# FFN down-projection spread over four PSUM banks, and a new split of the final normalisation's tiles between Vector and GpSimd

A Trainium2 kernel in raw Bass, reviewed for correctness before it was run.

## The reference

~~~python
import math
import jax, jax.numpy as jnp
from jax import lax
import numpy as np
D_MODEL = 2048
BATCH = 1
SEQ = 512
DEPTH = 1
MEM_LEN = 256
N_HEADS_A = 8
N_KV_A = 2
HEAD_DIM_A = 128
ATTN_WIDTH = N_HEADS_A * HEAD_DIM_A
KV_WIDTH = N_KV_A * HEAD_DIM_A
IDX_HEADS = 16
IDX_DIM = 64
TOPK_MAX = 256
BLOCK_Q = 128
REL_BUCKETS = 32
REL_MAX_DIST = 128
SSM_WIDTH = D_MODEL // 4
SSM_GROUP = 16
SSM_GROUPS = SSM_WIDTH // SSM_GROUP
SSM_STATE = 64
X_HEADS = 4
X_HEAD_DIM = 128
X_WIDTH = X_HEADS * X_HEAD_DIM
D_FF = (11 * D_MODEL) // 4
CONV_WIDTH = 3
EPS = 1e-6
IN_SPLITS = (ATTN_WIDTH, KV_WIDTH, KV_WIDTH, IDX_HEADS * IDX_DIM, IDX_DIM, IDX_HEADS, SSM_WIDTH, D_MODEL, D_MODEL)
IN_COLS = sum(IN_SPLITS)
kernel_name = "hybrid_dsa_s5_gated_block"
def rms_norm(x, g):
    xf = x.astype(jnp.float32)
    y = xf * lax.rsqrt(jnp.mean(xf * xf, axis=-1, keepdims=True) + EPS)
    return (y * g.astype(jnp.float32)).astype(x.dtype)
def t5_bucket(n):
    n = jnp.maximum(n, 0)
    max_exact = REL_BUCKETS // 2
    nf = jnp.maximum(n, 1).astype(jnp.float32)
    large = max_exact + (jnp.log(nf / max_exact) / math.log(REL_MAX_DIST / max_exact)
                         * (REL_BUCKETS - max_exact)).astype(jnp.int32)
    large = jnp.minimum(large, REL_BUCKETS - 1)
    return jnp.where(n < max_exact, n, large)
def sparse_attention(q, k, v, qi, ki, wi, rel_bias):
    B, S = q.shape[0], q.shape[1]
    nb = S // BLOCK_Q
    k_sel = min(TOPK_MAX, S // 4)
    grp = N_HEADS_A // N_KV_A
    scale = HEAD_DIM_A ** -0.5
    neg = jnp.finfo(jnp.float32).min
    key_pos = jnp.arange(S, dtype=jnp.int32)
    def to_blocks(a):
        return jnp.moveaxis(a.reshape((B, nb, BLOCK_Q) + a.shape[2:]), 1, 0)
    starts = jnp.arange(nb, dtype=jnp.int32) * BLOCK_Q
    def one_block(args):
        qb, qib, wib, start = args
        q_pos = start + jnp.arange(BLOCK_Q, dtype=jnp.int32)
        causal = key_pos[None, :] <= q_pos[:, None]
        dots = jnp.einsum('bqhd,bsd->bqhs', qib, ki)
        idx_score = jnp.einsum('bqh,bqhs->bqs', wib, jax.nn.relu(dots)).astype(jnp.float32)
        idx_score = jnp.where(causal[None], idx_score, -jnp.inf)
        _, sel = lax.top_k(idx_score, k_sel)
        k_g = jax.vmap(lambda kk, ii: kk[ii])(k, sel)
        v_g = jax.vmap(lambda vv, ii: vv[ii])(v, sel)
        qg = qb.reshape(B, BLOCK_Q, N_KV_A, grp, HEAD_DIM_A)
        logits = jnp.einsum('bqhgd,bqnhd->bqhgn', qg, k_g).astype(jnp.float32) * scale
        dist = q_pos[None, :, None] - sel
        bias = rel_bias[t5_bucket(dist)].astype(jnp.float32)
        bias = bias.reshape(B, BLOCK_Q, k_sel, N_KV_A, grp).transpose(0, 1, 3, 4, 2)
        valid = (dist >= 0)[:, :, None, None, :]
        logits = jnp.where(valid, logits + bias, neg)
        p = jax.nn.softmax(logits, axis=-1).astype(v.dtype)
        out = jnp.einsum('bqhgn,bqnhd->bqhgd', p, v_g)
        return out.reshape(B, BLOCK_Q, ATTN_WIDTH)
    outs = lax.map(one_block, (to_blocks(q), to_blocks(qi), to_blocks(wi), starts))
    return jnp.moveaxis(outs, 0, 1).reshape(B, S, ATTN_WIDTH)
def s5_branch(u, lam_re, lam_im, log_dt, b_re, b_im, c_re, c_im, d_skip, w_glu, b_glu):
    B, S, _ = u.shape
    ug = u.reshape(B, S, SSM_GROUPS, SSM_GROUP).astype(jnp.float32)
    dt = jnp.exp(log_dt.astype(jnp.float32))[:, None]
    lr = lam_re.astype(jnp.float32)
    li = lam_im.astype(jnp.float32)
    mag = jnp.exp(lr * dt)
    ar = mag * jnp.cos(li * dt)
    ai = mag * jnp.sin(li * dt)
    den = lr * lr + li * li
    nr = ar - 1.0
    coef_r = (nr * lr + ai * li) / den
    coef_i = (ai * lr - nr * li) / den
    br = b_re.astype(jnp.float32)
    bi = b_im.astype(jnp.float32)
    bbar_re = coef_r[..., None] * br - coef_i[..., None] * bi
    bbar_im = coef_r[..., None] * bi + coef_i[..., None] * br
    bu_re = jnp.einsum('bsgc,gpc->bsgp', ug, bbar_re)
    bu_im = jnp.einsum('bsgc,gpc->bsgp', ug, bbar_im)
    a_re = jnp.broadcast_to(ar, bu_re.shape)
    a_im = jnp.broadcast_to(ai, bu_im.shape)
    def combine(left, right):
        a1r, a1i, b1r, b1i = left
        a2r, a2i, b2r, b2i = right
        return (a2r * a1r - a2i * a1i,
                a2r * a1i + a2i * a1r,
                a2r * b1r - a2i * b1i + b2r,
                a2r * b1i + a2i * b1r + b2i)
    _, _, xr, xi = lax.associative_scan(combine, (a_re, a_im, bu_re, bu_im), axis=1)
    y = (jnp.einsum('bsgp,gcp->bsgc', xr, c_re.astype(jnp.float32))
         - jnp.einsum('bsgp,gcp->bsgc', xi, c_im.astype(jnp.float32))
         + d_skip.astype(jnp.float32) * ug)
    y = y.reshape(B, S, SSM_WIDTH).astype(u.dtype)
    g = jax.nn.gelu(y)
    return g * jax.nn.sigmoid(g @ w_glu + b_glu)
def cross_attention(h, mem_n, wq, wkv, wo):
    B, S, _ = h.shape
    M = mem_n.shape[1]
    q = (h @ wq).reshape(B, S, X_HEADS, X_HEAD_DIM)
    k, v = jnp.split(mem_n @ wkv, 2, axis=-1)
    k = k.reshape(B, M, X_HEADS, X_HEAD_DIM)
    v = v.reshape(B, M, X_HEADS, X_HEAD_DIM)
    logits = jnp.einsum('bshd,bmhd->bhsm', q, k).astype(jnp.float32) * (X_HEAD_DIM ** -0.5)
    p = jax.nn.softmax(logits, axis=-1).astype(v.dtype)
    out = jnp.einsum('bhsm,bmhd->bshd', p, v).reshape(B, S, X_WIDTH)
    return out @ wo
def conv_ffn(u, w_up, conv_w, conv_b, w_down):
    hdn = u @ w_up
    c = hdn.shape[-1]
    hdn = lax.conv_general_dilated(hdn, conv_w[:, None, :].astype(hdn.dtype), window_strides=(1,),
                                   padding=[(CONV_WIDTH - 1, 0)],
                                   dimension_numbers=('NWC', 'WIO', 'NWC'),
                                   feature_group_count=c) + conv_b
    a, b = jnp.split(hdn, 2, axis=-1)
    return (jax.nn.silu(a) * b) @ w_down
def setup_inputs(seed: int = 0) -> dict:
    key = jax.random.key(seed)
    ks = jax.random.split(key, 32)
    L = DEPTH
    f32 = jnp.float32
    def nrm(k, shape, scale):
        return jax.random.normal(k, shape, f32) * scale
    def gain(k, shape):
        return 1.0 + 0.02 * jax.random.normal(k, shape, f32)
    lam_re = -0.5 + 0.01 * jax.random.normal(ks[5], (L, SSM_GROUPS, SSM_STATE), f32)
    lam_im = (math.pi * jnp.arange(SSM_STATE, dtype=f32))[None, None, :] \
        + 0.01 * jax.random.normal(ks[6], (L, SSM_GROUPS, SSM_STATE), f32)
    uu = jax.random.uniform(ks[7], (L, SSM_GROUPS), f32)
    log_dt = math.log(1e-3) + uu * (math.log(1e-1) - math.log(1e-3))
    return {
        'x': nrm(ks[0], (BATCH, SEQ, D_MODEL), 1.0),
        'mem': nrm(ks[1], (BATCH, MEM_LEN, D_MODEL), 1.0),
        'rel_bias': nrm(ks[2], (REL_BUCKETS, N_HEADS_A), 0.1),
        'norm_mix': gain(ks[3], (L, D_MODEL)),
        'w_in': nrm(ks[4], (L, D_MODEL, IN_COLS), D_MODEL ** -0.5),
        'ssm_lambda_re': lam_re,
        'ssm_lambda_im': lam_im,
        'ssm_log_dt': log_dt,
        'ssm_b_re': nrm(ks[8], (L, SSM_GROUPS, SSM_STATE, SSM_GROUP), (2 * SSM_GROUP) ** -0.5),
        'ssm_b_im': nrm(ks[9], (L, SSM_GROUPS, SSM_STATE, SSM_GROUP), (2 * SSM_GROUP) ** -0.5),
        'ssm_c_re': nrm(ks[10], (L, SSM_GROUPS, SSM_GROUP, SSM_STATE), (2 * SSM_STATE) ** -0.5),
        'ssm_c_im': nrm(ks[11], (L, SSM_GROUPS, SSM_GROUP, SSM_STATE), (2 * SSM_STATE) ** -0.5),
        'ssm_d': nrm(ks[12], (L, SSM_GROUPS, SSM_GROUP), 1.0),
        'ssm_w_glu': nrm(ks[13], (L, SSM_WIDTH, SSM_WIDTH), SSM_WIDTH ** -0.5),
        'ssm_b_glu': nrm(ks[14], (L, SSM_WIDTH), 0.02),
        'w_branch_a': nrm(ks[15], (L, ATTN_WIDTH, D_MODEL), ATTN_WIDTH ** -0.5),
        'w_branch_b': nrm(ks[16], (L, SSM_WIDTH, D_MODEL), SSM_WIDTH ** -0.5),
        'w_out': nrm(ks[17], (L, D_MODEL, D_MODEL), D_MODEL ** -0.5),
        'norm_cross': gain(ks[18], (L, D_MODEL)),
        'norm_mem': gain(ks[19], (L, D_MODEL)),
        'w_cross_q': nrm(ks[20], (L, D_MODEL, X_WIDTH), D_MODEL ** -0.5),
        'w_cross_kv': nrm(ks[21], (L, D_MODEL, 2 * X_WIDTH), D_MODEL ** -0.5),
        'w_cross_o': nrm(ks[22], (L, X_WIDTH, D_MODEL), X_WIDTH ** -0.5),
        'norm_ffn': gain(ks[23], (L, D_MODEL)),
        'w_up': nrm(ks[24], (L, D_MODEL, 2 * D_FF), D_MODEL ** -0.5),
        'ffn_conv_w': nrm(ks[25], (L, CONV_WIDTH, 2 * D_FF), CONV_WIDTH ** -0.5),
        'ffn_conv_b': nrm(ks[26], (L, 2 * D_FF), 0.02),
        'w_down': nrm(ks[27], (L, D_FF, D_MODEL), D_FF ** -0.5),
        'norm_final': gain(ks[28], (D_MODEL,)),
    }
def reference(x, mem, rel_bias, norm_mix, w_in, ssm_lambda_re, ssm_lambda_im, ssm_log_dt,
              ssm_b_re, ssm_b_im, ssm_c_re, ssm_c_im, ssm_d, ssm_w_glu, ssm_b_glu,
              w_branch_a, w_branch_b, w_out, norm_cross, norm_mem, w_cross_q, w_cross_kv,
              w_cross_o, norm_ffn, w_up, ffn_conv_w, ffn_conv_b, w_down, norm_final):
    B, S, _ = x.shape
    offsets = [int(o) for o in np.cumsum(IN_SPLITS)[:-1]]
    idx_w_scale = (IDX_HEADS * IDX_DIM) ** -0.5
    for l in range(DEPTH):
        u = rms_norm(x, norm_mix[l])
        q, k, v, qi, ki, wi, s_in, g_a, g_b = jnp.split(u @ w_in[l], offsets, axis=-1)
        y_a = sparse_attention(
            q.reshape(B, S, N_HEADS_A, HEAD_DIM_A),
            k.reshape(B, S, N_KV_A, HEAD_DIM_A),
            v.reshape(B, S, N_KV_A, HEAD_DIM_A),
            qi.reshape(B, S, IDX_HEADS, IDX_DIM), ki, wi * idx_w_scale, rel_bias)
        y_b = s5_branch(s_in, ssm_lambda_re[l], ssm_lambda_im[l], ssm_log_dt[l], ssm_b_re[l],
                        ssm_b_im[l], ssm_c_re[l], ssm_c_im[l], ssm_d[l], ssm_w_glu[l], ssm_b_glu[l])
        z = jax.nn.sigmoid(g_a) * (y_a @ w_branch_a[l]) + jax.nn.sigmoid(g_b) * (y_b @ w_branch_b[l])
        x = x + z @ w_out[l]
        x = x + cross_attention(rms_norm(x, norm_cross[l]), rms_norm(mem, norm_mem[l]),
                                w_cross_q[l], w_cross_kv[l], w_cross_o[l])
        x = x + conv_ffn(rms_norm(x, norm_ffn[l]), w_up[l], ffn_conv_w[l], ffn_conv_b[l], w_down[l])
    return rms_norm(x, norm_final)
_drawn_inputs = setup_inputs
def setup_inputs(seed=0):
    import zlib
    import numpy as np
    out = dict(_drawn_inputs(seed))
    spreads = {}
    factors = {'rel_bias': 6.751,
     'norm_mix': 4.491,
     'ssm_lambda_re': 64.0,
     'ssm_lambda_im': 36.664,
     'ssm_log_dt': 37.528,
     'ssm_b_re': 50.816,
     'ssm_b_im': 52.56,
     'ssm_c_re': 51.016,
     'ssm_c_im': 50.936,
     'ssm_b_glu': 8.0,
     'norm_cross': 8.0,
     'norm_mem': 8.0,
     'norm_ffn': 3.911,
     'ffn_conv_b': 4.023,
     'norm_final': 7.462}
    for name, (base, spread) in spreads.items():
        noise = np.random.default_rng([zlib.crc32(name.encode()), seed]).standard_normal(out[name].shape)
        drawn = base * np.exp(spread * noise) if base else spread * noise
        out[name] = __import__('jax').numpy.asarray(drawn.astype(out[name].dtype))
    for name, factor in factors.items():
        out[name] = (out[name] * factor).astype(out[name].dtype)
    return out
~~~

## The kernel before

This version passed the check below.

Parts that the change does not touch are left out, as marked.

~~~python
from contextlib import ExitStack, contextmanager
import numpy as np
import concourse.bass as bass
from concourse import mybir
F32 = mybir.dt.float32
F32R = mybir.dt.float32r
ALU = mybir.AluOpType
ACT = mybir.ActivationFunctionType
AX_X = mybir.AxisListType.X
P = 128
D = 2048
T = 512
KD = D // P
QT = T // P
M = 256
MT = M // P
HEADS, KVH, DH = 8, 2, 128
IH, ID = 16, 64
TOPK = min(256, T // 4)
BUCKETS = 32
SSM = D // 4
SB = SSM // P
GROUPS, GC, GP = 32, 16, 64
ST = GROUPS * GP // P
TPB = ST // SB
XH = 4
DFF = 11 * D // 4
FB = DFF // P
CH = 4
NCH = FB // CH
EPS = 1e-6
NEG = -1.0e30
LOWEST = -3.0e38
UT = 4
RING = 4
QS = float(DH) ** -0.5
WSCALE = float(IH * ID) ** -0.5
TWO_PI = 6.283185307179586
C1 = 6.28125
C2 = float(np.float32(TWO_PI - C1))
ROUND = 12582912.0
GELU_C = 2.0 * (2.0 / np.pi) ** 0.5
FLO = 32
FHI = T // FLO
KEYS = [P * (t + 1) for t in range(QT)]
OFF = [sum(KEYS[:t]) for t in range(QT)]
KOFF = [sum(T - P * j for j in range(t)) for t in range(QT)]
PAIRS = sum(KEYS)
PARAMS = [("g_mix", KD), ("g_cross", KD), ("g_mem", KD), ("g_ffn", KD), ("g_final", KD),
          ("ident", P), ("causal", P), ("lam_re", ST), ("lam_im", ST), ("log_dt", ST),
          ("b_glu", SB), ("d_skip", SB), ("conv_b", 2 * FB), ("conv_w", 2 * FB * 3)]
PCOL = {}
_at = 0
for _name, _n in PARAMS:
    PCOL[_name] = (_at, _n)
    _at += _n
NPARAM = _at
SPAN = T + P
PI_IN = 3.1415925
N_SPLIT_BEFORE_Q = 1 + 8 + KVH
N_SPLIT_BEFORE_B = N_SPLIT_BEFORE_Q + HEADS + SB
N_SPLIT_BEFORE_XQ = N_SPLIT_BEFORE_B + XH
UNITS_BEFORE_OUT = (1 + 8 + 2 * KVH + SB + HEADS) * (KD // UT) + KD * (KD // UT + 2) + KD * (KD // UT) + SB + KD
FIRST_POOL_CUT = (1 + 8) * (KD // UT) + 4
UNITS_D = KD // UT
N_UNITS = ((1 + 8 + 4 + 4 + 8) * UNITS_D + 16 * (UNITS_D + 2) + 16 * UNITS_D + SB + 16 + 16 * UNITS_D
           + 4 * UNITS_D + KD + 4 * UNITS_D + 16 + 2 * FB * UNITS_D + NCH * 16)
class Count:
    def __init__(self, const=0, terms=()):
        self.const, self.terms = const, tuple(terms)
    def plus(self, k):
        return Count(self.const + k, self.terms)
    def times(self, k):
        return Count(self.const * k, [(r, f * k) for r, f in self.terms])
    def value(self):
        v = self.const
        for register, factor in self.terms:
            v = register * factor + v
        return v
class Tally:
    def __init__(self, eng):
        self.eng, self.at = eng, {}
    def now(self, name):
        return self.at.setdefault(name, Count())
    def move(self, name, k=1):
        self.at[name] = self.now(name).plus(k)
    def value(self, name):
        return self.now(name).value()
    def next(self, name, k=1):
        self.move(name, k)
        return self.value(name)
    def due(self, name, k=1):
        self.move(name, k)
        c = self.now(name)
        assert c.const > 0 or not c.terms, name
        return c.const > 0
    def register(self, name):
        c = self.now(name)
        return self.eng.snap(self.eng.to_reg(c.value())) if c.terms else c.value()
    def add(self, name):
        self.move(name)
        return 1
    @contextmanager
    def loop(self, trips, **per):
        start = dict(self.at)
        with self.eng.Fori(0, trips) as i:
            for name, k in per.items():
                c = start.get(name, Count())
                self.at[name] = Count(c.const, c.terms + ((i, k),))
            yield i
            for name, c in self.at.items():
                moved = c.const - start.get(name, Count()).const
                assert moved == per.get(name, 0), (name, moved, per.get(name, 0))
        for name, k in per.items():
            self.at[name] = start.get(name, Count()).plus(k * trips)
def layer(nc, wstream, xt, memt, params, b_re, b_im, c_re, c_im, rel, onehot, strips, out):
    ctx = ExitStack()
    with ctx:
        def sb(name, shape, dt=F32, on=ctx):
            return on.enter_context(nc.sbuf_tensor(name, [P] + list(shape), dt))
# ... lines 121 to 184 left out
                cost, sint = sb("cost", [T], F32, f), sb("sint", [T], F32, f)
                wr, wi = sb("wr", [T], F32, f), sb("wi", [T], F32, f)
                zr, zi = sb("zr", [T], F32, f), sb("zi", [T], F32, f)
                rot = sb("rot", [T], F32, f)
                u_now = sb("u_now", [T], F32, f)
                bb_now = sb("bb_now", [2, P], F32, f)
                c_now = sb("c_now", [2, TPB, 2 * GC], F32, f)
        with ExitStack() as e:
            g_hi, g_lo = sb("g_hi", [SB, T], F32R, e), sb("g_lo", [SB, T], F32R, e)
            yb_hi, yb_lo = sb("yb_hi", [SB, T], F32R, e), sb("yb_lo", [SB, T], F32R, e)
        bank = [ctx.enter_context(nc.psum_tensor(f"bank{i}", [P, T], F32)) for i in range(8)]
        proj, pair, turn, attn = bank[0:2], bank[2:4], bank[4:7], bank[7]
        sems = {}
        for names in ("raw0 raw1 raw2 raw3 w_hi w_lo units_done proj_read",
                      "params_in x_again strip_out strip_in dup_in out_stored s5_in",
                      "act_hi_done act_lo_done ones_set square_done square_read sumsq_total inverse_done",
                      "root_done hi_done lo_done dve_step pool_step act_step wi_turned",
                      "dots_done relu_done dots_added bias_product bias_row v_turned v_hi_done v_lo_done",
                      "mask_done biasm_done logits_done logits_read shifted exp_done prob_done",
                      "turn_done pt_hi_done pt_lo_done attn_done attn_hi_done attn_lo_done",
                      "s5_scaled s5_exp s5_angles s5_sines s5_steps s5_tables s5_padded bb_turned bb_kept",
                      "bu_done states_done y_done slots_set gate_done gelu_in gelu_mid gelu_done",
                      "mem_hi_done mem_lo_done mem_summed mem_total conv_in conv_done silu_done h_ready",
                      "gained scaled_v scaled_p newton_done",
                      "y_kept c_set mixed gelu_out glu_done g_hi_done h_hi_done h_lo_done mem_in gate_b_done bu_read"):
            for n in names.split():
                sems[n] = ctx.enter_context(nc.semaphore(n))
        x_in = [ctx.enter_context(nc.semaphore(f"x_in{i}")) for i in range(8)]
# ... lines 213 to 218 left out
        block = ctx.enter_context(nc.Block())
        @block.sync
        def _(sp):
            sp.dma_start(par[:], params).then_inc(sems["params_in"], 16)
            w = Tally(sp)
            for s in range(RING):
                sp.dma_start(raw[:, s, :], wstream[s]).then_inc(sems[f"raw{s}"], 16)
            w.at["w_lo"] = Count(0)
            with w.loop(N_UNITS // RING - 1, w_lo=RING) as i:
                for s in range(RING):
                    sp.wait_ge(sems["w_lo"], w.next("w_lo"))
                    sp.dma_start(raw[:, s, :], wstream[(i + 1) * RING + s]).then_inc(sems[f"raw{s}"], 16)
            for m in range(0, KD, 2):
                sp.wait_ge(sems["scaled_v"], m // 2 + 1)
                sp.dma_start(out[:, m, :], res[:, m, :]).then_inc(sems["out_stored"], 16)
            sp.wait_ge(sems["out_stored"], 16 * KD)
        @block.tensor
        def _(pe):
            w = Tally(pe)
            w.at["proj_read"] = Count(-2)
            def three(out_, hi_w, lo_w, hi_a, lo_a, start, stop):
                nc.tensor.matmul(out_, hi_w, hi_a, start=start, stop=False)
                nc.tensor.matmul(out_, hi_w, lo_a, start=False, stop=False)
                return nc.tensor.matmul(out_, lo_w, hi_a, start=False, stop=stop)
            def unit(out_, hi, lo, q, last, first=None, ready=None):
                slot = w.now("unit").const % RING
                pe.wait_ge(sems["w_lo"], w.next("w_lo"))
                for kk in range(UT):
                    if ready:
                        pe.wait_ge(sems[ready], w.next(ready))
                    c = slice(kk * P, (kk + 1) * P)
                    ins = three(out_, whi[:, slot, c], wlo[:, slot, c], hi(q * UT + kk), lo(q * UT + kk),
                                (q == 0) and kk == 0, last and kk == UT - 1)
                ins.then_inc(sems["units_done"], w.add("units_done"))
                w.move("unit")
            def tiles(t):
                return lambda k: t[:, k, :]
            def project(hi, lo, units, cols=T, ready=None, between=()):
                out_ = proj[w.now("block").const % 2][:, 0:cols]
                if w.due("proj_read"):
                    pe.wait_ge(sems["proj_read"], w.value("proj_read"))
                for q in range(units):
                    unit(out_, tiles(hi), tiles(lo), q, q == units - 1, ready=ready)
                    if q < len(between) and between[q]:
                        between[q]()
                w.move("block")
            def total():
                pe.wait_ge(sems["square_read"], w.next("square_read", KD))
                nc.tensor.matmul(turn[0][:, :], ones[:, :], sumsq[:, :], start=True, stop=True).then_inc(
                    sems["sumsq_total"], w.add("sumsq_total"))
            pe.wait_ge(sems["ones_set"], 1)
            project(act_hi, act_lo, UNITS_D, ready="act_lo_done")
            total()
            project(act_hi, act_lo, UNITS_D)
# ... lines 273 to 286 left out
            pe.wait_ge(sems["bias_row"], 1)
            for dst, src in ((turn[1], bb_re), (turn[2], bb_im)):
                for jb in range(SB):
                    ins = nc.tensor.transpose(dst[:, jb * P:(jb + 1) * P], src[:, jb * P:(jb + 1) * P], ident)
                ins.then_inc(sems["bb_turned"], w.add("bb_turned"))
            pe.wait_ge(sems["dup_in"], 32)
# ... lines 293 to 302 left out
            def turn_v(j):
                pe.wait_ge(sems["proj_read"], w.now("staged").plus(1).value())
                slot = w.now("staged").const % 2
                pe.wait_ge(sems["bb_kept"], 2)
                for kt in range(QT):
# ... lines 308 to 311 left out
            project(act_hi, act_lo, UNITS_D)
            w.at["staged"] = w.now("block").plus(-1)
            project(act_hi, act_lo, UNITS_D, between=(None, lambda: turn_v(0)))
            w.at["staged"] = w.now("block").plus(-1)
            project(act_hi, act_lo, UNITS_D, between=(None, lambda: turn_v(1)))
            project(act_hi, act_lo, UNITS_D)
            def logits(h):
                pe.wait_ge(sems["lo_done"], w.next("lo_done:q"))
                for n, t in enumerate(range(QT - 1, -1, -1)):
                    if w.due("logits_read"):
                        pe.wait_ge(sems["logits_read"], w.value("logits_read"))
# ... lines 323 to 327 left out
            def turn_prob():
                pe.wait_ge(sems["prob_done"], w.next("prob_done"))
                if w.due("pt_lo_done:free", 3):
                    pe.wait_ge(sems["pt_lo_done"], w.value("pt_lo_done:free"))
                for b, kts in enumerate(((0,), (1,), (2, 3))):
                    at = 0
                    for kt in kts:
# ... lines 335 to 432 left out
            for k in range(KD):
                slot = w.now("unit").const % RING
                pe.wait_ge(sems["w_lo"], w.next("w_lo"))
                for t in range(MT):
# ... lines 437 to 439 left out
                ins.then_inc(sems["units_done"], w.add("units_done"))
                w.move("unit")
            def x_logits(h):
                pe.wait_ge(sems["lo_done"], w.next("lo_done:q"))
# ... lines 444 to 474 left out
            for h in range(XH):
                project(act_hi, act_lo, UNITS_D,
                        between=((lambda: x_logits(h - 1)) if h >= 1 else None,
                                 (lambda: x_weigh(h - 2)) if h >= 2 else None, None,
                                 x_turn if h >= 1 else None))
# ... lines 480 to 484 left out
            with w.loop(4, **four):
                for _ in range(4):
                    project(oc_hi, oc_lo, 1)
            def up():
                for _ in range(2):
                    project(act_hi, act_lo, UNITS_D)
            def down(part, last=False):
                hi, lo = h_hi[:, part * CH:(part + 1) * CH, :], h_lo[:, part * CH:(part + 1) * CH, :]
                w.move("h_lo_done", CH)
                count = w.register("h_lo_done")
                pe.wait_ge(sems["ones_set"], 1)
                pe.wait_ge(sems["h_lo_done"], count)
                with w.loop(4, **four):
                    for _ in range(4):
                        project(hi, lo, 1)
            w.at["act_lo_done"] = Count(3 * KD)
            project(act_hi, act_lo, UNITS_D, ready="act_lo_done")
            total()
            project(act_hi, act_lo, UNITS_D)
            pair_of = {k: 2 * v for k, v in dict(w_lo=UNITS_D, units_done=UNITS_D, unit=UNITS_D, block=1, proj_read=1).items()}
            with w.loop(3, **pair_of):
                up()
            n = 2 * CH * 2 * UNITS_D + 2 * 16
            with w.loop((NCH - 1) // 2, w_lo=n, units_done=n, unit=n, block=2 * (2 * CH + 16), proj_read=2 * (2 * CH + 16),
                        h_lo_done=2 * CH):
                for part in range(2):
                    up()
# ... lines 512 to 517 left out
        def _(dve):
            w = Tally(dve)
            def step(ins):
                ins.then_inc(sems["dve_step"], w.add("dve_step"))
                dve.wait_ge(sems["dve_step"], w.value("dve_step"))
            def mult(out_, a, b):
                return nc.vector.tensor_tensor(out_, a, b, ALU.mult)
            def minus(out_, a, b):
                return nc.vector.tensor_tensor(out_, a, b, ALU.subtract)
            def plus(out_, a, b):
                return nc.vector.tensor_tensor(out_, a, b, ALU.add)
            def cut(k=1):
                for _ in range(k):
                    slot = w.now("cut").const % RING
                    dve.wait_ge(sems["w_hi"], w.next("w_hi"))
                    minus(wlo[:, slot, :], raw[:, slot, :], whi[:, slot, :].bitcast(F32)).then_inc(
                        sems["w_lo"], w.add("w_lo"))
                    w.move("cut")
            def arrived(units):
                dve.wait_ge(sems["units_done"], w.next("units_done", units))
                b = w.now("block").const % 2
                w.move("block")
                return proj[b], b
            def scaled(units, extra=None, cols=slice(0, T), by=None):
                src, b = arrived(units)
                by = rstd[:, :] if by is None else by
                dst = stage[:, b, cols]
                if extra is None:
                    ins = mult(dst, src[:, cols], by)
                else:
                    ins = nc.vector.scalar_tensor_tensor(out=dst, in0=src[:, cols], scalar=extra, in1=by,
                                                         op0=ALU.mult, op1=ALU.mult)
                ins.then_inc(sems["proj_read"], w.add("proj_read"))
                return b
            def low(dst, b, cols=slice(0, T), rows=slice(0, P), hi=None):
                dve.wait_ge(sems["hi_done"], w.next("hi_done"))
                minus(dst, stage[rows, b, cols], hi.bitcast(F32)).then_inc(sems["lo_done"], w.add("lo_done"))
            def inverse_rms():
                dve.wait_ge(sems["sumsq_total"], w.next("sumsq_total"))
# ... lines 557 to 649 left out
            for dst, src in ((bbt_re, turn[1]), (bbt_im, turn[2])):
                dve.wait_ge(sems["bb_turned"], w.next("bb_turned"))
                nc.vector.tensor_copy(dst[:, :, :], src[:, :].rearrange("p (j s) -> p j s", j=SB)).then_inc(
                    sems["bb_kept"], w.add("bb_kept"))
            for t in range(QT - 1, 0, -1):
# ... lines 655 to 665 left out
            def apart_step(ins):
# ... lines 667 to 669 left out
                dve.wait_ge(sems["dve_step"], count)
            def rounds(src, last=False):
                for t in range(QT - 1, 0, -1):
                    a, n = OFF[t] - P, KEYS[t]
# ... lines 674 to 690 left out
            def s_block(j):
                src, _ = arrived(UNITS_D)
                mult(s_in[:, j, :], src[:, :], rstd[:, :]).then_inc(sems["proj_read"], w.add("proj_read"))
            assert TOPK // 8 == 16
            more(3)
# ... lines 696 to 747 left out
            def turned_low(parts):
                for b, (dst, hi, n) in enumerate(parts):
                    dve.wait_ge(sems["pt_hi_done"], w.next("pt_hi_done"))
                    minus(dst, turn[b][:, 0:n], hi.bitcast(F32)).then_inc(sems["pt_lo_done"], w.add("pt_lo_done"))
            def attn_low(dst, hi):
                dve.wait_ge(sems["attn_hi_done"], w.next("attn_hi_done"))
                minus(dst, attn[:, :], hi.bitcast(F32)).then_inc(sems["attn_lo_done"], w.add("attn_lo_done"))
            PROBS = [prob[:, OFF[t]:OFF[t] + KEYS[t]] for t in range(QT)]
            TURNED = [(pt_lo[:, a:b], pt_hi[:, a:b], b - a) for a, b in ((0, T), (T, KOFF[2]), (KOFF[2], PAIRS))]
            def query_block(lo, hi, units=UNITS_D):
                b = scaled(units, extra=QS)
                low(lo, b, hi=hi)
# ... lines 760 to 816 left out
            def gated(jb, jj, prev=None):
# ... lines 818 to 824 left out
                turn_back()
                src, _ = arrived(2)
                dve.wait_ge(sems["gate_done"], w.next("gate_done"))
                mult(res[:, bass.ds(tile, 1), :].squeeze(1), src[:, :], stage[:, b, :]).then_inc(
                    sems["proj_read"], w.add("proj_read"))
            w.at["y_done"] = Count(0)
# ... lines 831 to 867 left out
            for j in range(SB):
                src, b = arrived(1)
                nc.vector.tensor_scalar(stage[:, b, :], src[:, :], col("b_glu", j), None, ALU.add).then_inc(
                    sems["proj_read"], w.add("proj_read"))
                dve.wait_ge(sems["gate_done"], w.next("gate_done"))
                mult(stage[:, b, :], stage[:, b, :], s_in[:, j, :]).then_inc(sems["glu_done"], w.add("glu_done"))
                dve.wait_ge(sems["glu_done"], w.value("glu_done"))
                low(yb_lo[:, j, :], b, hi=yb_hi[:, j, :])
            dve.wait_ge(sems["lo_done"], w.value("lo_done"))
            with w.loop(4, units_done=8, block=2, proj_read=2, **{"gate_b_done:free": 2}):
# ... lines 878 to 880 left out
            with w.loop(4, units_done=4, block=4, proj_read=4, mixed=4, act_hi_done=4, act_lo_done=4) as i:
                for k in range(4):
                    m = i * 4 + k
                    src, b = arrived(1)
                    r = res[:, bass.ds(m, 1), :].squeeze(1)
                    mult(stage[:, b, :], src[:, :], sig_b[:, bass.ds(m, 1), :].squeeze(1)).then_inc(
                        sems["proj_read"], w.add("proj_read"))
                    dve.wait_ge(sems["proj_read"], w.value("proj_read"))
                    plus(r, r, stage[:, b, :]).then_inc(sems["mixed"], w.add("mixed"))
                    dve.wait_ge(sems["act_hi_done"], w.next("act_hi_done"))
                    minus(act_lo[:, bass.ds(m, 1), :].squeeze(1), r,
                          act_hi[:, bass.ds(m, 1), :].squeeze(1).bitcast(F32)).then_inc(
                              sems["act_lo_done"], w.add("act_lo_done"))
            def add_block(m, units):
                src, _ = arrived(units)
                r = res[:, bass.ds(m, 1), :].squeeze(1)
                plus(r, r, src[:, :]).then_inc(sems["proj_read"], w.add("proj_read"))
            w.at["cut"] = w.at["w_hi"] = w.at["w_lo"] = Count(UNITS_BEFORE_OUT + 4)
            dve.wait_ge(sems["w_lo"], w.value("w_lo"))
            step(nc.vector.memset(mem_acc[:, :], 0.0))
            def mem_low(m):
                r = mem_raw[:, bass.ds(m, 1), :].squeeze(1)
                dve.wait_ge(sems["mem_hi_done"], w.next("mem_hi_done"))
                nc.vector.scalar_tensor_tensor(
              out=mem_lo[:, bass.ds(m, 1), :].squeeze(1), in0=r, scalar=col("g_mem", m),
              in1=mem_hi[:, bass.ds(m, 1), :].squeeze(1).bitcast(F32), op0=ALU.mult, op1=ALU.subtract).then_inc(
                  sems["mem_lo_done"], w.add("mem_lo_done"))
                dve.wait_ge(sems["mem_lo_done"], w.value("mem_lo_done"))
# ... lines 909 to 911 left out
            dve.wait_ge(sems["x_again"], 64)
            add_block(0, UNITS_D)
            cut(4)
            add_block(1, UNITS_D)
            with w.loop(KD // 2 - 1, w_hi=8, w_lo=8, cut=8, units_done=8, block=2, proj_read=2, mem_hi_done=2, mem_lo_done=2,
                        dve_step=4) as i:
                for k in range(2):
                    mem_low(i * 2 + k)
                    cut(4)
                    add_block(i * 2 + (k + 2), UNITS_D)
            mem_low(KD - 2)
            mem_low(KD - 1)
# ... lines 924 to 935 left out
            MEMC = slice(0, M)
            def mem_key(h):
                b = scaled(UNITS_D, cols=MEMC, by=rmem[:, 0:M])
                low(kc_lo[:, h, :], b, cols=MEMC, hi=kc_hi[:, h, :])
            mem_key(0)
            for k in range(4, 8):
# ... lines 942 to 959 left out
            XPARTS = [xprob[:, t, :] for t in range(QT)]
            XTURNED = [(xpt_lo[:, b, :], xpt_hi[:, b, :], T) for b in range(MT)]
# ... lines 962 to 985 left out
            with w.loop(4, w_hi=4, w_lo=4, cut=4, units_done=4, block=4, proj_read=4, act_hi_done=4, act_lo_done=4) as i:
                for k in range(4):
                    cut()
                    m = i * 4 + k
                    add_block(m, 1)
                    dve.wait_ge(sems["proj_read"], w.value("proj_read"))
                    low_tile(m, "g_ffn")
            step(nc.vector.memset(padded[:, :, 0:2], 0.0))
            def up_block(p, which):
                src, b = arrived(UNITS_D)
                blk = p + FB * which
                mult(padded[:, which, 2:T + 2], src[:, :], rstd[:, :]).then_inc(sems["proj_read"], w.add("proj_read"))
                dve.wait_ge(sems["conv_in"], w.next("conv_in"))
                c = conv[:, which, :]
# ... lines 1000 to 1016 left out
            PAIR = dict(w_hi=8, w_lo=8, cut=8, units_done=8, block=2, proj_read=2, conv_in=2, dve_step=2, conv_done=2,
# ... lines 1018 to 1020 left out
                up(i + 1, i + 1)
            n = 16 * CH + 2 * 16
            with w.loop((NCH - 1) // 2, w_hi=n, w_lo=n, cut=n, units_done=n, block=4 * CH + 32, proj_read=4 * CH + 32,
                        conv_in=4 * CH, dve_step=4 * CH, conv_done=4 * CH, silu_done=2 * CH, h_ready=2 * CH,
                        h_hi_done=2 * CH, h_lo_done=2 * CH) as c:
                for part in range(2):
                    first = c * (2 * CH) + CH * (part + 1)
                    h0 = CH * (1 - part)
                    up(first, h0)
                    with w.loop(4, w_hi=4, w_lo=4, cut=4, units_done=4, block=4, proj_read=4) as i:
                        for k in range(4):
                            cut()
                            add_block(i * 4 + k, 1)
                    with w.loop(CH - 1, **PAIR) as i:
                        up(first + i + 1, i + (h0 + 1))
            with w.loop(3, w_hi=4, w_lo=4, cut=4, units_done=4, block=4, proj_read=4) as i:
                for k in range(4):
                    cut()
                    add_block(i * 4 + k, 1)
            for k in range(12, KD):
                add_block(k, 1)
            inverse_rms()
            nc.vector.memset(small[:, 0:1], 0.0).then_inc(sems["newton_done"], w.add("newton_done"))
            for m in range(0, KD, 2):
                nc.vector.scalar_tensor_tensor(out=res[:, m, :], in0=res[:, m, :], scalar=col("g_final", m),
                                               in1=rstd[:, :], op0=ALU.mult, op1=ALU.mult).then_inc(
                                                   sems["scaled_v"], w.add("scaled_v"))
        @block.scalar
        def _(act):
            w = Tally(act)
            w.at["square_read:free"] = Count(-2)
            def copy(out_, in_, scale=1.0):
                return nc.scalar.activation(out_, in_, ACT.Copy, scale=scale)
            def at(t, i):
                return t[:, bass.ds(i, 1), :].squeeze(1)
            def cut(k=1):
                for _ in range(k):
                    n = w.now("cut")
                    slot = n.const % RING
                    act.wait_ge(sems[f"raw{slot}"], n.times(16 // RING).plus(16 - 16 // RING * slot).value())
                    if n.const >= RING:
                        act.wait_ge(sems["units_done"], n.plus(1 - RING).value())
                    copy(whi[:, slot, :], raw[:, slot, :]).then_inc(sems["w_hi"], w.add("w_hi"))
                    w.move("cut")
            def high_tile(i, gain):
                act.wait_ge(sems["ones_set"], 1)
# ... lines 1067 to 1078 left out
            def staged():
                act.wait_ge(sems["proj_read"], w.next("proj_read"))
                b = w.now("block").const % 2
                w.move("block")
                return b
            def skip(k=1):
                w.move("proj_read", k)
                w.move("block", k)
            def high(dst, cols=slice(0, T), rows=slice(0, P)):
                b = staged()
                act.wait_ge(sems["ones_set"], 1)
                copy(dst, stage[rows, b, cols]).then_inc(sems["hi_done"], w.add("hi_done"))
            for i in range(8):
                act.dma_start(res[:, 2 * i:2 * i + 2, :], xt[:, 2 * i:2 * i + 2, :]).then_inc(x_in[i], 16)
            flat = "p (j c) -> p j c"
            for dst, src in ((s5t[:, 0, :], b_re), (s5t[:, 1, :], b_im), (cc_re[:, :, :].rearrange("p j c -> p (j c)"), c_re),
                             (cc_im[:, :, :].rearrange("p j c -> p (j c)"), c_im),
                             (rel_sb[0:BUCKETS, :], rel), (onehot_sb[0:BUCKETS, :], onehot)):
                act.dma_start(dst, src).then_inc(sems["s5_in"], 16)
            act.wait_ge(sems["params_in"], 16)
            act.wait_ge(sems["ones_set"], 1)
# ... lines 1100 to 1174 left out
            PROBS = [prob[:, OFF[t]:OFF[t] + KEYS[t]] for t in range(QT)]
            TURNED = [(pt_hi[:, a:b], b - a) for a, b in ((0, T), (T, KOFF[2]), (KOFF[2], PAIRS))]
# ... lines 1177 to 1285 left out
            MEMC = slice(0, M)
# ... lines 1287 to 1291 left out
            for h in range(1, XH):
                high(kc_hi[:, h, :], cols=MEMC)
                if h < 3:
                    for k in range(4 * (h + 1), 4 * (h + 2)):
# ... lines 1296 to 1302 left out
            XPARTS = [xprob[:, t, :] for t in range(QT)]
            XLOGITS = [pair[t // 2][:, (t % 2) * M:(t % 2 + 1) * M] for t in range(QT)]
            XTURNED = [(xpt_hi[:, b, :], T) for b in range(MT)]
# ... lines 1306 to 1344 left out
            PAIR = dict(w_hi=8, cut=8, proj_read=2, block=2, conv_in=2, conv_done=2, silu_done=1, h_ready=1, h_hi_done=1)
# ... lines 1346 to 1357 left out
                        skip(4)
                    with w.loop(CH - 1, **PAIR) as i:
                        up(first + i + 1, i + (h0 + 1))
            def last_block(m, k):
                staged()
                square(m, k)
            with w.loop(3, w_hi=4, cut=4, proj_read=4, block=4, square_done=4, **{"square_read:free": 4}) as i:
                for k in range(4):
                    cut()
                    last_block(i * 4 + k, k)
            for k in range(12, KD):
                last_block(k, k)
            for m in range(1, KD, 2):
                nc.scalar.activation(res[:, m, :], res[:, m, :], ACT.Copy, scale=col("g_final", m)).then_inc(
                    sems["gained"], w.add("gained"))
            root(rstd[:, :])
            for m in range(1, KD, 2):
                act.wait_ge(sems["scaled_p"], w.next("scaled_p"))
                act.dma_start(out[:, m, :], res[:, m, :]).then_inc(sems["out_stored"], 16)
        @block.gpsimd
        def _(pool):
            w = Tally(pool)
            def tt(out_, a, b, op):
                return nc.gpsimd.tensor_tensor(out_, a, b, op)
            def step(ins):
                ins.then_inc(sems["pool_step"], w.add("pool_step"))
                pool.wait_ge(sems["pool_step"], w.value("pool_step"))
            def cut(k=1):
                for _ in range(k):
                    slot = w.now("cut").const % RING
                    pool.wait_ge(sems["w_hi"], w.next("w_hi"))
                    tt(wlo[:, slot, :], raw[:, slot, :], whi[:, slot, :].bitcast(F32), ALU.subtract).then_inc(
                        sems["w_lo"], w.add("w_lo"))
                    w.move("cut")
            def add_squares():
                step(nc.gpsimd.memset(sumsq[:, :], 0.0))
# ... lines 1394 to 1426 left out
            def strip_load(h):
                src = bass.AP(tensor=strips.tensor, offset=h * P * (SPAN + 1) + P - 1, ap=[[SPAN, P], [1, T]])
                pool.dma_start(strip[:, :], src).then_inc(sems["strip_in"], 16)
            w.at["cut"] = w.at["w_hi"] = w.at["w_lo"] = Count(FIRST_POOL_CUT)
            pool.wait_ge(sems["w_lo"], w.value("w_lo"))
# ... lines 1432 to 1449 left out
                if i == 0:
                    pool.wait_ge(sems["mask_done"], w.next("mask_done"))
                bias_and_mask(i)
                if i + 1 < HEADS:
                    strip_load(i + 1)
                cut(2 if i else 0)
            with w.loop((UNITS_BEFORE_OUT + 4 - FIRST_POOL_CUT - 24 - HEADS * 4) // 4, w_hi=4, w_lo=4, cut=4):
                cut(4)
            for _ in range(3):
                pool.wait_ge(sems["sumsq_total"], w.next("sumsq_total"))
                add_squares()
            pool.wait_ge(sems["newton_done"], w.next("newton_done"))
            for m in range(1, KD, 2):
                pool.wait_ge(sems["gained"], w.next("gained"))
                tt(res[:, m, :], res[:, m, :], rstd[:, :], ALU.mult).then_inc(sems["scaled_p"], w.add("scaled_p"))
def t5_buckets():
    n = np.maximum(T - 1 - np.arange(SPAN), 0)
    exact = BUCKETS // 2
    nf = np.maximum(n, 1).astype(np.float32)
    large = exact + (np.log(nf / np.float32(exact)) / np.float32(np.log(128 / exact))
                     * np.float32(BUCKETS - exact)).astype(np.int32)
    return np.where(n < exact, n, np.minimum(large, BUCKETS - 1))
def units(wt):
    k, m = wt.shape
    return wt.reshape(k // T, UT, P, m // P, P).transpose(3, 0, 2, 1, 4).reshape(m // P, k // T, P, T)
def columns(v):
    return np.asarray(v).reshape(-1, P).T
def weight_stream(w_in, w_glu, w_a, w_b, w_out, w_q, w_kv, w_o, w_up, w_down):
# ... lines 1478 to 1481 left out
    q, k, v, qi, ki, wi, s, ga, gb = np.split(w_in, cuts[:-1], axis=1)
    put(units(np.concatenate([ki, wi, np.zeros((D, P - ID - IH), np.float32)], axis=1)))
    for m in (qi, k, v):
        put(units(m))
    s = units(s)
    put(s[2:4])
    put(units(q))
    put(s[0:2])
    ga, a, gb, b = units(ga), units(w_a), units(gb), units(w_b)
    for m in range(KD):
        put(ga[m])
        put(a[m])
    put(gb[0:8])
    put(units(w_glu))
    put(gb[8:16])
    put(b)
    put(units(w_out))
    put(units(w_kv[:, :XH * P]))
    put(w_kv[:, XH * P:])
    put(units(w_q))
    put(units(w_o))
    up, down = units(w_up), w_down
    for c in range(NCH + 1):
        for p in range(CH):
# ... lines 1506 to 1508 left out
            if p == 0 and c > 0:
                put(units(down[(c - 1) * CH * P:c * CH * P]))
    return np.concatenate(parts, axis=0)
def kernel(**inputs):
# ... lines 1513 to 1548 left out
    args = [nc.dram_tensor(n, v.shape, mybir.dt.from_np(v.dtype), kind="ExternalInput").ap() for n, v in arrays.items()]
    strips = nc.dram_tensor("strips", (HEADS, P, SPAN + 1), F32, kind="Internal").ap()
    out = nc.dram_tensor("out", (P, KD, T), F32, kind="ExternalOutput").ap()
# ... lines 1552 to 1555 left out
~~~

## The change

The down projection has one-unit blocks, so two PSUM banks make TensorE wait for each VectorE add. The change rotates those blocks over four banks, the two idle attention banks followed by the two projection banks, and relaxes the `proj_read` wait by two blocks while the down loop runs. The final scaling is also rebalanced: VectorE and the sync queue take eleven tiles, and ScalarE and GpSimd take five.

~~~diff
--- before.py
+++ after.py
@@ -61,8 +61,10 @@
 N_SPLIT_BEFORE_B = N_SPLIT_BEFORE_Q + HEADS + SB
 N_SPLIT_BEFORE_XQ = N_SPLIT_BEFORE_B + XH
 UNITS_BEFORE_OUT = (1 + 8 + 2 * KVH + SB + HEADS) * (KD // UT) + KD * (KD // UT + 2) + KD * (KD // UT) + SB + KD
 FIRST_POOL_CUT = (1 + 8) * (KD // UT) + 4
+P_TILES = [m for m in range(KD) if m % 3 == 1]
+V_TILES = [m for m in range(KD) if m % 3 != 1]
 UNITS_D = KD // UT
 N_UNITS = ((1 + 8 + 4 + 4 + 8) * UNITS_D + 16 * (UNITS_D + 2) + 16 * UNITS_D + SB + 16 + 16 * UNITS_D
            + 4 * UNITS_D + KD + 4 * UNITS_D + 16 + 2 * FB * UNITS_D + NCH * 16)
 class Count:
@@ -193,8 +195,9 @@
             g_hi, g_lo = sb("g_hi", [SB, T], F32R, e), sb("g_lo", [SB, T], F32R, e)
             yb_hi, yb_lo = sb("yb_hi", [SB, T], F32R, e), sb("yb_lo", [SB, T], F32R, e)
         bank = [ctx.enter_context(nc.psum_tensor(f"bank{i}", [P, T], F32)) for i in range(8)]
         proj, pair, turn, attn = bank[0:2], bank[2:4], bank[4:7], bank[7]
+        down_bank = bank[2:4] + bank[0:2]
         sems = {}
         for names in ("raw0 raw1 raw2 raw3 w_hi w_lo units_done proj_read",
                       "params_in x_again strip_out strip_in dup_in out_stored s5_in",
                       "act_hi_done act_lo_done ones_set square_done square_read sumsq_total inverse_done",
@@ -227,10 +230,10 @@
             with w.loop(N_UNITS // RING - 1, w_lo=RING) as i:
                 for s in range(RING):
                     sp.wait_ge(sems["w_lo"], w.next("w_lo"))
                     sp.dma_start(raw[:, s, :], wstream[(i + 1) * RING + s]).then_inc(sems[f"raw{s}"], 16)
-            for m in range(0, KD, 2):
-                sp.wait_ge(sems["scaled_v"], m // 2 + 1)
+            for n, m in enumerate(V_TILES):
+                sp.wait_ge(sems["scaled_v"], n + 1)
                 sp.dma_start(out[:, m, :], res[:, m, :]).then_inc(sems["out_stored"], 16)
             sp.wait_ge(sems["out_stored"], 16 * KD)
         @block.tensor
         def _(pe):
@@ -252,10 +255,10 @@
                 ins.then_inc(sems["units_done"], w.add("units_done"))
                 w.move("unit")
             def tiles(t):
                 return lambda k: t[:, k, :]
-            def project(hi, lo, units, cols=T, ready=None, between=()):
-                out_ = proj[w.now("block").const % 2][:, 0:cols]
+            def project(hi, lo, units, cols=T, ready=None, between=(), to=None):
+                out_ = (to or proj[w.now("block").const % 2])[:, 0:cols]
                 if w.due("proj_read"):
                     pe.wait_ge(sems["proj_read"], w.value("proj_read"))
                 for q in range(units):
                     unit(out_, tiles(hi), tiles(lo), q, q == units - 1, ready=ready)
@@ -493,11 +496,13 @@
                 w.move("h_lo_done", CH)
                 count = w.register("h_lo_done")
                 pe.wait_ge(sems["ones_set"], 1)
                 pe.wait_ge(sems["h_lo_done"], count)
+                w.move("proj_read", -2)
                 with w.loop(4, **four):
-                    for _ in range(4):
-                        project(hi, lo, 1)
+                    for k in range(4):
+                        project(hi, lo, 1, to=down_bank[k])
+                w.move("proj_read", 2)
             w.at["act_lo_done"] = Count(3 * KD)
             project(act_hi, act_lo, UNITS_D, ready="act_lo_done")
             total()
             project(act_hi, act_lo, UNITS_D)
@@ -890,10 +895,11 @@
                     dve.wait_ge(sems["act_hi_done"], w.next("act_hi_done"))
                     minus(act_lo[:, bass.ds(m, 1), :].squeeze(1), r,
                           act_hi[:, bass.ds(m, 1), :].squeeze(1).bitcast(F32)).then_inc(
                               sems["act_lo_done"], w.add("act_lo_done"))
-            def add_block(m, units):
+            def add_block(m, units, at=None):
                 src, _ = arrived(units)
+                src = at or src
                 r = res[:, bass.ds(m, 1), :].squeeze(1)
                 plus(r, r, src[:, :]).then_inc(sems["proj_read"], w.add("proj_read"))
             w.at["cut"] = w.at["w_hi"] = w.at["w_lo"] = Count(UNITS_BEFORE_OUT + 4)
             dve.wait_ge(sems["w_lo"], w.value("w_lo"))
@@ -1029,20 +1035,20 @@
                     up(first, h0)
                     with w.loop(4, w_hi=4, w_lo=4, cut=4, units_done=4, block=4, proj_read=4) as i:
                         for k in range(4):
                             cut()
-                            add_block(i * 4 + k, 1)
+                            add_block(i * 4 + k, 1, down_bank[k])
                     with w.loop(CH - 1, **PAIR) as i:
                         up(first + i + 1, i + (h0 + 1))
             with w.loop(3, w_hi=4, w_lo=4, cut=4, units_done=4, block=4, proj_read=4) as i:
                 for k in range(4):
                     cut()
-                    add_block(i * 4 + k, 1)
+                    add_block(i * 4 + k, 1, down_bank[k])
             for k in range(12, KD):
-                add_block(k, 1)
+                add_block(k, 1, down_bank[k % 4])
             inverse_rms()
             nc.vector.memset(small[:, 0:1], 0.0).then_inc(sems["newton_done"], w.add("newton_done"))
-            for m in range(0, KD, 2):
+            for m in V_TILES:
                 nc.vector.scalar_tensor_tensor(out=res[:, m, :], in0=res[:, m, :], scalar=col("g_final", m),
                                                in1=rstd[:, :], op0=ALU.mult, op1=ALU.mult).then_inc(
                                                    sems["scaled_v"], w.add("scaled_v"))
         @block.scalar
@@ -1366,13 +1372,13 @@
                     cut()
                     last_block(i * 4 + k, k)
             for k in range(12, KD):
                 last_block(k, k)
-            for m in range(1, KD, 2):
+            for m in P_TILES:
                 nc.scalar.activation(res[:, m, :], res[:, m, :], ACT.Copy, scale=col("g_final", m)).then_inc(
                     sems["gained"], w.add("gained"))
             root(rstd[:, :])
-            for m in range(1, KD, 2):
+            for m in P_TILES:
                 act.wait_ge(sems["scaled_p"], w.next("scaled_p"))
                 act.dma_start(out[:, m, :], res[:, m, :]).then_inc(sems["out_stored"], 16)
         @block.gpsimd
         def _(pool):
@@ -1458,9 +1464,9 @@
             for _ in range(3):
                 pool.wait_ge(sems["sumsq_total"], w.next("sumsq_total"))
                 add_squares()
             pool.wait_ge(sems["newton_done"], w.next("newton_done"))
-            for m in range(1, KD, 2):
+            for m in P_TILES:
                 pool.wait_ge(sems["gained"], w.next("gained"))
                 tt(res[:, m, :], res[:, m, :], rstd[:, :], ALU.mult).then_inc(sems["scaled_p"], w.add("scaled_p"))
 def t5_buckets():
     n = np.maximum(T - 1 - np.arange(SPAN), 0)
~~~

## The check

The check is the build for the chip, then a run in the instruction-level simulator with its race detector on. The run must end, and the outputs must be finite and agree with the reference within bounds. The ways it can end:

A. it passes
B. a data race: two accesses to the same memory (SBUF, PSUM or DRAM) that nothing orders, a PSUM bank conflict among them
C. a semaphore race: a wait that different increments can meet, or an increment or clear that is not ordered with a wait and can change what the wait sees
D. deadlock or hang: instructions wait on each other for ever, whether the build finds the cycle, the simulator stops, or the run times out
E. NaN or inf turns up in an output or on the way
F. wrong values: finite, but they differ from the reference by more than the check allows
G. a read of memory that was never written or still holds another tile's data, or an access out of bounds
H. the build refuses the kernel: no space, an operand or instruction that the hardware rules do not allow, or a check of the builder such as low-precision accumulation
I. the chip stops the program with an error

## The review, before the run

**Final scaling.** `P_TILES` is 1, 4, 7, 10, 13, and `V_TILES` is the other eleven. Together they cover all 16 tiles once.
- Sync waits `scaled_v` at 1..11, and VectorE increments it 11 times in the same order.
- `gained` and `scaled_p` are counted five times on every side.
- `out_stored` still reaches `16 * KD`. Safe.

**Tally bookkeeping.** The −2 and +2 moves cancel outside the inner loop. The inner loop still moves `proj_read` by 4 per trip, so the assertion in `loop` holds. The constant is far above zero, so `due` always emits a wait. Only VectorE increments `proj_read` here, so there is no semaphore race. No wait exceeds its old value, so no new deadlock is seen.

**Bank agreement.** TensorE writes `down_bank[k]`. VectorE reads `down_bank[k]`, or `down_bank[k % 4]` for 12..15. These match. `at or src` and `to or ...` rely on a tensor handle being truthy, a small build risk.

**Banks 2 and 3.** Their last users are the cross-attention logits. These are consumed before the `w_cross_o` projection and the FFN norm. Safe through that chain.

**Banks 0 and 1 at the edges of the down loop.** This deserves the least trust. Number the blocks from 0. With `w.at["proj_read"] = Count(-2)`, block n normally waits for `proj_read >= n-1`, meaning blocks up to n−2 were read. Inside `down` it waits for n−3, meaning blocks up to n−4. Let N be the first down block.
- In steady state block n reuses the bank of n−4. Correct.
- Entry: block N+2 writes `bank[0]` knowing only that blocks through N−2 were read. This needs block N−1 not to be in bank 0, so N must be even.
- Exit: block N+16 is an up block in `proj[N % 2]`, with blocks through N+14 known read. Block N+15 sits in `bank[1]`. This too needs N even.

Parity of N, from the weight stream and the `arrived` calls:
- The input projections give 1+8+2+2+4+8 = 25.
- `ga`/`a` pairs give 32, `gb` 16, GLU 4, `b` 16, `out` 16.
- Cross keys give 4, cross queries 4, `w_cross_o` 16.
- The cross-value loop moves `unit` in the visible lines and shows no `block` move. If it counted its two tiles as blocks, parity would not change.

The total is 133. The first FFN chunk adds 8 and the next `up()` adds 2, so N = 143, which is odd. Later chunks add even counts, so it stays odd.

With N odd:
- Block 142, the second up block, is in bank 0. Block 145 (k=2) writes bank 0 after waiting only for 142 reads, which covers blocks 0..141.
- Block 158 (k=15) is in bank 1. Block 159 is the next up block and goes to `proj[1]`, also bank 1. It waits for 158 reads, which covers blocks 0..157 only.

**Does another wait close it?** `w_lo` is the candidate. The last down loop makes 12 cuts and then four adds with none, so cuts run four units ahead. The first unit of block 159 is therefore cut at k=12, before `add_block(15)`. TensorE can start block 159 as soon as block 158's matmuls end. VectorE still has to do its k=15 `cut()`, which itself needs `units_done` for block 158, and only then reads bank 1 with `plus(r, r, src[:, :])`. Nothing orders that read against the `start=True` write. The `h_lo_done` wait stands before the down loop and cannot help the exit. The old alternation `proj[block % 2]` was independent of parity; the fixed order `bank[2:4] + bank[0:2]` is not.

The result would be wrong `res` values and a same-bank collision. The race detector should report the unordered access first. The remaining doubt is a hidden odd block move.

A 0.10, B 0.81, C 0.01, D 0.02, E 0.01, F 0.03, G 0.01, H 0.01, I 0.00

Forecast: B

## The result

The version failed with a data race.

~~~text
PsumBankConflict: PSUM bank conflict (core 0): PE WRITE(bank0) and the earlier DVE READ(bank0) both use PSUM bank 0, partitions 0-31, and nothing orders them: the earlier instruction is DVE instruction #1324 and engine PE is only synchronized with DVE instructions through #1322. Two engines may not access one 2048-byte PSUM bank within the same 32-partition quadrant at the same time, reads included and whether or not their bytes overlap (here partitions 0-127 on DVE and 0-127 on PE): the bank is one single-ported RAM per partition and the hardware does not arbitrate. On trn2 the NEFF runs to completion and NRT reports TRAINIUM_NC_ERROR_TYPE_PSUM_COLLISION (NRT_EXEC_COMPLETED_WITH_ERR, code 1004), a colliding read can return corrupted data and a colliding Activation or DVE write is mostly dropped; measured for every pairing of a PE write, an Activation read or write and a DVE read or write in one block, clean across quadrants and across banks. Order the two with a semaphore wait, or put them on different banks. (neuron-cc's scheduler fences such pairs, in a pass concourse does not run; Tile serializes the accesses to each PSUM bank.)
Prior Instruction I-8077 : DVE TensorTensor wait:S[units_done]>=R[DVE_tmp_8024] out=[dt.float32@padded_set+516:[[1028, 128], [1, 512]]] in=[dt.float32@bank0_set:[[512, 128], [1, 512]], dt.float32@rstd_set:[[512, 128], [1, 512]]] op=AluOpType.mult  update:S[proj_read]++1
Current Instruction I-4643 :  PE Matmult wait:S[w_lo]>=R[PE_tmp_4640] out=[dt.float32@bank0_set:[[512, 128], [1, 512]]] in=[dt.float32r@h_hi_set:[[4096, 128], [1, 512]], dt.float32r@whi_set+1024:[[2048, 128], [1, 128]]] start_tensor_calc=True stop_tensor_calc=False tile_size=(128, 128) tile_position=(0, 0) 
~~~

## The repair

A later version passed the same check. Against the failing version:

~~~diff
--- before.py
+++ after.py
@@ -190,19 +190,19 @@
                 rot = sb("rot", [T], F32, f)
                 u_now = sb("u_now", [T], F32, f)
                 bb_now = sb("bb_now", [2, P], F32, f)
                 c_now = sb("c_now", [2, TPB, 2 * GC], F32, f)
         with ExitStack() as e:
             g_hi, g_lo = sb("g_hi", [SB, T], F32R, e), sb("g_lo", [SB, T], F32R, e)
             yb_hi, yb_lo = sb("yb_hi", [SB, T], F32R, e), sb("yb_lo", [SB, T], F32R, e)
         bank = [ctx.enter_context(nc.psum_tensor(f"bank{i}", [P, T], F32)) for i in range(8)]
         proj, pair, turn, attn = bank[0:2], bank[2:4], bank[4:7], bank[7]
-        down_bank = bank[2:4] + bank[0:2]
+        down_bank = [bank[2], bank[3], bank[1], bank[0]]
         sems = {}
         for names in ("raw0 raw1 raw2 raw3 w_hi w_lo units_done proj_read",
                       "params_in x_again strip_out strip_in dup_in out_stored s5_in",
                       "act_hi_done act_lo_done ones_set square_done square_read sumsq_total inverse_done",
                       "root_done hi_done lo_done dve_step pool_step act_step wi_turned",
                       "dots_done relu_done dots_added bias_product bias_row v_turned v_hi_done v_lo_done",
                       "mask_done biasm_done logits_done logits_read shifted exp_done prob_done",
                       "turn_done pt_hi_done pt_lo_done attn_done attn_hi_done attn_lo_done",
                       "s5_scaled s5_exp s5_angles s5_sines s5_steps s5_tables s5_padded bb_turned bb_kept",
~~~

## Why

The fault is the bank order in `down_bank = bank[2:4] + bank[0:2]`, taken together with the looser wait, `w.move("proj_read", -2)`.

**What the wait guarantees.** Number the blocks from 0. TensorE starts from `w.at["proj_read"] = Count(-2)`. Before block n, `project` therefore waits until VectorE has read blocks 0..n−2. Inside `down` the count is two lower, so it guarantees only blocks 0..n−4. That is right when the previous user of the bank is block n−4, which holds inside the down loop. It does not hold automatically at the loop's edges, where the neighbouring blocks go to `proj[w.now("block").const % 2]`.

**Entry.** The review counts the first down block as N = 143, an odd number. Then:
- block 141 (first half of the up pair) is in bank 1;
- block 142 (second half) is in bank 0;
- blocks 143 and 144 go to banks 2 and 3;
- block 145, k=2, goes to `down_bank[2]`, which is bank 0, knowing only that blocks 0..141 were read.

VectorE's read of block 142 is unordered against that write.

**The message fits.** The prior instruction is the `mult` in `up_block`. Its output `padded_set+516` is 514 + 2, so `which` is 1, the second up block, and it reads bank 0. This confirms the parity. The current instruction has `start_tensor_calc=True`, takes `h_hi_set` from its start, and takes weights from `whi_set+1024`. With 512 columns per slot, that is slot 2. The unit counts before the loop are multiples of four, so slot 2 is k=2.

The `w_lo` wait does not close the gap. The weights run four units ahead, so the cut for k=2 comes before the read of block 142. TensorE being synchronised through #1322 with the read at #1324 fits the third of four cuts, but the lines of `up` that would prove this are left out. `h_lo_done` is awaited for the previous chunk, before the loop.

**Exit.** The same order leaves a second hole. Block N+15 is in bank 1. Block N+16 is odd, so it also goes to bank 1, after a wait that covers only blocks up to N+14. The tool stopped at the entry conflict, so no run shows this one. The final down has no projection after it.

**The repair.** It swaps the last two banks: `[bank[2], bank[3], bank[1], bank[0]]`. With N odd:
- block N+2 writes bank 1, last used by block N−2, which its wait covers;
- block N+3 writes bank 0, last used by block N−1, also covered;
- block N+16 writes bank 1, last used by block N+14, covered;
- block N+17 writes bank 0, last used by block N+15, covered.

No wait changed. The existing waits now cover each bank's previous user, so this is a cure and not a silenced check. VectorE follows automatically, because `add_block` takes its bank from the same list. N stays odd for every chunk: 24 blocks separate successive downs in the loop, and the last is 16 + 6 = 22 after its predecessor.

`V_TILES`, `P_TILES`, the `to`/`at` arguments and the paired `w.move("proj_read", 2)` stay as they were in the version that passed. None of them had to change.

**Not settled.** The trip of the chunk loop is not printed. Whether values would also have been wrong is not shown.

## On a chip

Yes, if the two accesses meet in time: the Trainium skill's page "PSUM — Partial Sum Buffer" says a TensorE write against a VectorE read of the same bank and quadrant is not arbitrated, ends with status 1004 and can corrupt the read. If TensorE instead reached bank 0 before VectorE had read it, the up block would be overwritten, which follows from the code. Whether the timing on a chip brings either about is not shown; TensorE issues 24 matmuls for the two blocks in between.

## The review in hindsight

The review named the fault and its exact place: "Block 145 (k=2) writes bank 0 after waiting only for 142 reads, which covers blocks 0..141." The deciding step was to turn the semaphore count into "which blocks are known read", then ask what the condition needs at the loop's edges ("N must be even"), and count the blocks to find N odd. The tool's bank 0, `padded_set+516` and slot 2 fit that case, though the trip is not printed.

There is one small gap. The question "Does another wait close it?" was worked through only for the exit, at block 159, while the run failed at the entry. The entry needed the same test against `w_lo`. `PAIR` has `cut=8` for two blocks and the weights run four units ahead, which points to the cut for k=2 preceding the read of block 142. The conclusion was unaffected.

## What to carry to other kernels

When a loop gets its own buffer rotation and a looser wait, check the first trips and the first blocks after the loop as well as the steady state. For each write, name the bank's previous user and check that the wait covers it. If code outside the loop picks buffers by a running count modulo two, a fixed order inside the loop has to agree with that count's parity on entry and on exit, so count it out. Here reordering the list was enough, with no wait changed.
